# A change to a kernel

A Trainium2 kernel in Tile. Each change is traced through the code before it is run; then its result is given, and at the end why.

## The inputs

From the reference program:

~~~python
D_MODEL = 1024
BATCH = 1
SEQ = 512
DEPTH = 2
DEC_BATCH = 8
DEC_SEQ = 1
PAST_LEN = 2048
PAGE_SIZE = 128
N_A = DEPTH // 2
N_B = DEPTH - N_A
CONV_EXPAND = 2
D_CONV = CONV_EXPAND * D_MODEL
CONV_WIDTH = 3
N_HEADS = 16
HEAD_DIM = D_MODEL // N_HEADS
KV_HEADS = 4
GROUP = N_HEADS // KV_HEADS
D_ATTN = N_HEADS * HEAD_DIM
N_BRANCH = 3
CMP_STRIDE = 16
CMP_LEN = 2 * CMP_STRIDE
CMP_HIDDEN = HEAD_DIM
SEL_BLOCK = 64
SEL_TOPK = 16
WINDOW = 512
Q_BLOCK = 128
EPS = 1e-6
NEG = -1e30
FORCE = 1e9
SCALE = HEAD_DIM ** -0.5
kernel_name = 'yoco_shortconv_nsa_step'
_drawn_inputs = setup_inputs
def setup_inputs(seed: int = 0) -> dict:
    key = jax.random.key(seed)
    ks = jax.random.split(key, 20)
    n_pages = PAST_LEN // PAGE_SIZE
    n_used = DEC_BATCH * n_pages
    n_pool = n_used + max(1, n_used // 4)
    win_keep = min(WINDOW, PAST_LEN)
    def nrm(k, shape, scale):
        return jax.random.normal(k, shape, jnp.float32) * scale
    page_table = jax.random.permutation(ks[0], n_pool)[:n_used].reshape(DEC_BATCH, n_pages).astype(jnp.int32)
    return {
        'x_prompt': nrm(ks[1], (BATCH, SEQ, D_MODEL), 1.0),
        'x_sample': nrm(ks[2], (DEC_BATCH, DEC_SEQ, D_MODEL), 1.0),
        'cache_conv': nrm(ks[3], (N_A, DEC_BATCH, CONV_WIDTH - 1, D_CONV), 1.0),
        'cache_cmp_kv': nrm(ks[4], (n_pool, PAGE_SIZE, 2, KV_HEADS, HEAD_DIM), 1.0),
        'cache_sel_kv': nrm(ks[5], (n_pool, PAGE_SIZE, 2, KV_HEADS, HEAD_DIM), 1.0),
        'cache_win_kv': nrm(ks[6], (DEC_BATCH, win_keep, 2, KV_HEADS, HEAD_DIM), 1.0),
        'page_table': page_table,
        'norm_a': 1.0 + nrm(ks[7], (N_A, D_MODEL), 0.01),
        'conv_w_in': nrm(ks[8], (N_A, D_MODEL, 4 * D_CONV), D_MODEL ** -0.5),
        'conv_w': nrm(ks[9], (N_A, CONV_WIDTH, D_CONV), CONV_WIDTH ** -0.5),
        'conv_w_out': nrm(ks[10], (N_A, D_CONV, D_MODEL), D_CONV ** -0.5),
        'norm_kv': 1.0 + nrm(ks[11], (D_MODEL,), 0.01),
        'w_kv': nrm(ks[12], (D_MODEL, N_BRANCH * 2 * KV_HEADS * HEAD_DIM), D_MODEL ** -0.5),
        'cmp_pe': nrm(ks[13], (2, CMP_LEN, HEAD_DIM), 0.1),
        'cmp_w1': nrm(ks[14], (2, CMP_LEN * HEAD_DIM, CMP_HIDDEN), (CMP_LEN * HEAD_DIM) ** -0.5),
        'cmp_w2': nrm(ks[15], (2, CMP_HIDDEN, HEAD_DIM), CMP_HIDDEN ** -0.5),
        'norm_b': 1.0 + nrm(ks[16], (N_B, D_MODEL), 0.01),
        'w_qg': nrm(ks[17], (N_B, D_MODEL, 2 * D_ATTN + N_BRANCH * N_HEADS), D_MODEL ** -0.5),
        'w_o': nrm(ks[18], (N_B, D_ATTN, D_MODEL), D_ATTN ** -0.5),
        'norm_f': 1.0 + nrm(ks[19], (D_MODEL,), 0.01),
    }
def setup_inputs(seed=0):
    import zlib
    import numpy as np
    out = dict(_drawn_inputs(seed))
    spreads = {}
    factors = {'cache_cmp_kv': 2.849,
     'cache_sel_kv': 3.748,
     'norm_a': 3.998,
     'norm_kv': 28.914,
     'cmp_pe': 4.085,
     'norm_b': 8.0,
     'norm_f': 32.275}
    for name, (base, spread) in spreads.items():
        noise = np.random.default_rng([zlib.crc32(name.encode()), seed]).standard_normal(out[name].shape)
        drawn = base * np.exp(spread * noise) if base else spread * noise
        out[name] = __import__('jax').numpy.asarray(drawn.astype(out[name].dtype))
    for name, factor in factors.items():
        out[name] = (out[name] * factor).astype(out[name].dtype)
    return out
~~~

## The kernel

This version passes the check below. Parts that the changes do not touch are left out, as marked.

~~~python
from contextlib import ExitStack
import numpy as np
import concourse.bass as bass
import concourse.mybir as mybir
from concourse.masks import make_identity
F32 = mybir.dt.float32
F32R = mybir.dt.float32r
BF16 = mybir.dt.bfloat16
I32 = mybir.dt.int32
AF = mybir.ActivationFunctionType
ALU = mybir.AluOpType
AX = mybir.AxisListType
PSUM = bass.MemoryType.PSUM
DM = 1024
KT = 8
NT = 512
NS = 8
T = NT + NS
HT = T // 2
DC = 2048
EPS = 1e-6
SCALE = 0.125
NEG = -1e30
TOPK = 16
RK = 0.8
NR = 1
WN = 0
RV = 0.4
QORD = (0, 1, 2, 3)
RE = 0.8
FG = 2
SF = 2.0
WE = 13
CA = (1, 3)
TO = (4, 0, 1, 2, 3)
ZP = (0, 1, 2)
YP = (0, 1, 2)
SK = 1
PX = (1, 3, 5)
HV = ()
WL = 6
WJ = (1, 2, 4, 6)
CONSTS = (("grp", 128, 128), ("mem", 128, 30), ("mb", 128, 8), ("em", 128, 512), ("sel", 128, 32), ("mw", 128, 512),
          ("cm", 128, 128), ("lt", 128, 900))
NCONST = sum(c[2] for c in CONSTS)
def constants():
# ... lines 47 to 62 left out
    return np.ascontiguousarray(np.concatenate([np.asarray(c[nm], np.float32) for nm, _, _ in CONSTS], 1))
def dram(ap, offset, dims):
    return bass.AP(tensor=ap.tensor, offset=ap.offset + offset, ap=dims)
class Yoco:
    def __init__(self, tc, I, O):
        self.tc = tc
        self.nc = tc.nc
        self.I = I
        self.O = O
    at_ring = 0
    at_out = 0
    last_head = False
    n_raw = 0
    n_val = 0
    at_w = {}
    pr = None
    def split(self, hi, lo, src, scale=None):
        nc = self.nc
        if scale is None:
            nc.scalar.activation(hi, src, AF.Copy)
            nc.vector.tensor_tensor(lo, src, hi.bitcast(F32), op=ALU.subtract)
        else:
            nc.scalar.activation(hi, src, AF.Copy, scale=scale)
            nc.vector.scalar_tensor_tensor(lo, src, scale, hi.bitcast(F32), op0=ALU.mult, op1=ALU.subtract)
    def split_p(self, hi, lo, src):
        self.nc.scalar.activation(hi, src, AF.Copy)
        self.nc.gpsimd.tensor_tensor(lo, src, hi.bitcast(F32), op=ALU.subtract)
    def mm3(self, out, sh, sl, mh, ml, first, last):
        mm = self.nc.tensor.matmul
        mm(out, sh, mh, start=first, stop=False)
        mm(out, sl, mh, start=False, stop=False)
        mm(out, sh, ml, start=False, stop=last)
    def rsq(self, dst, src, n):
        nc = self.nc
        p = src.shape[0]
        nc.vector.tensor_scalar(dst, src, 1.0 / DM, EPS, op0=ALU.mult, op1=ALU.add)
        nc.gpsimd.tensor_tensor(dst, dst, self.mhalf[:p, :n], op=ALU.pow)
    def psum2(self):
        t = self.pm.tile([128, 2, 512], F32, name="mm", bufs=2)
        return t[:, :, 0:HT]
    def psum1(self):
        pool, name, bufs = self.ring[self.at_ring % len(self.ring)]
        self.at_ring += 1
        return pool.tile([128, 512], F32, name=name, bufs=bufs)
    def build(self):
        tc = self.tc
        self.left = lambda **k: tc.alloc_tile_pool(side="left", reuse_waits="tile", **k)
        self.right = lambda **k: tc.alloc_tile_pool(side="right", reuse_waits="tile", **k)
        self.ps = self.psum("ps")
# ... lines 112 to 115 left out
        self.OZS = self.hp.tile([128, KT, 40], F32R, name="OZS")
        self.hT = self.hp.tile([128, KT, T], F32, name="hT", tag="hT")
# ... lines 118 to 125 left out
        self.X16 = self.wp.tile([128, 2, KT, T], F32R, name="X16", tag="X16")
# ... lines 127 to 137 left out
        self.kvp = self.left(name="kvp", bufs=1)
        self.VN = self.slot("VN", [128, 256], F32, "kx3")
        self.nc.gpsimd.memset(self.VN, 0.0)
        self.at = self.right(name="at", bufs=1)
# ... lines 142 to 153 left out
    def psum(self, name):
        return self.tc.alloc_tile_pool(name=name, bufs=1, space=PSUM, reuse_waits="tile")
    def slot(self, name, shape, dtype, tag):
        return self.gp.tile(shape, dtype, name=name, tag=tag)
    @staticmethod
    def weave(*gens):
        live = list(gens)
        acc = {}
        while live:
            for gw in list(live):
                g, w = gw
                acc[g] = acc.get(g, 0) + w
                while acc[g] >= 1:
                    acc[g] -= 1
                    if next(g, "end") == "end":
                        live.remove(gw)
                        break
    @staticmethod
    def mix(main, side, rate):
        acc = 0
        for _ in main:
            acc += rate
            while acc >= 1:
                acc -= 1
                next(side, None)
    @staticmethod
    def drain(side):
        for _ in side:
            pass
    def conv_steps(self):
        for jp in range(8):
            yield from self.conv_pair(jp)
            self.win_copy(jp)
            if jp == 7:
                self.conv_out()
            if jp in WJ:
                self.wo_prep(WJ.index(jp))
            if jp % 2 == 1:
                yield from self.w_out(jp // 2)
    def sample_steps(self):
        yield from self.sample_keys()
        yield from self.sample_values()
    def after_x(self):
        st = ExitStack()
        for i in self.x_done:
            st.enter_context(self.tc.issue_after(i.ins))
        return st
    def compress_steps(self):
        with self.after_x():
            self.conv_setup()
            self.w1_prep()
        for b in range(NS):
            yield from self.compress_sample(b)
    def setup(self):
        nc = self.nc
        I = self.I
        keep = self.keep
        self.ident = keep.tile([128, 128], F32, name="ident")
        make_identity(nc, self.ident)
        self.ones = keep.tile([128, 1], F32, name="ones")
        nc.vector.memset(self.ones, 1.0)
        self.r_h = keep.tile([128, 5], F32, name="r_h")
        self.mhalf = keep.tile([128, 8], F32, name="mhalf")
        nc.vector.memset(self.mhalf, -0.5)
        self.ptrow = keep.tile([1, 128], I32, name="ptrow")
        nc.gpsimd.dma_start(self.ptrow, dram(I["page_table"], 0, [[128, 1], [1, 128]]))
        io = self.cp.tile([128, KT], I32, name="io")
        nc.gpsimd.iota(io, pattern=[[1, KT]], base=0, channel_multiplier=KT)
        nc.vector.tensor_scalar(io, io, 63, None, op0=ALU.bitwise_and)
        self.iof = self.cp.tile([128, KT], F32, name="iof")
        nc.vector.tensor_copy(self.iof, io)
        self.cidx = keep.tile([128, NS, KT], I32, name="cidx")
# ... lines 226 to 228 left out
        for i, names in enumerate(((("norm_a", 8), ("conv_w", 48)), (("norm_kv", 8), ("norm_b", 8), ("cmp_pe", 32)))):
            n = sum(cnt for _, cnt in names)
            rows = self.cp.tile([64, 128], F32, name="rows%d" % i)
            cols = keep.tile([128, n], F32, name="cols%d" % i)
# ... lines 233 to 240 left out
    def columns(self, i):
        nc = self.nc
        cols, rows = self.cols[i], self.colrows[i]
        n = cols.shape[1]
        ps = self.psum1()
        nc.tensor.transpose(ps[:, :n], rows[:n, :], self.ident[:n, :n])
        nc.vector.tensor_copy(cols, ps[:, :n])
    def chunk_index(self):
        nc = self.nc
        pt = self.cp.tile([NS, 16], I32, name="pt")
        nc.gpsimd.dma_start(pt, self.I["page_table"])
        ptf = self.cp.tile([NS, 16], F32, name="ptf")
        nc.vector.tensor_copy(ptf, pt)
        pte = self.cp.tile([NS, 16, 8], F32, name="pte")
# ... lines 255 to 260 left out
    def col(self, nm, i):
        return self.colat[nm, i]
    def x_load(self):
        nc = self.nc
        I = self.I
        r = self.keep.tile([128, 5], F32, name="r_x")
        nc.vector.memset(r, 0.0)
        xt = [None] * 5
        for t in (4, 0, 1, 2, 3):
            x = self.cw.tile([128, DM], F32, name="xin%d" % t, tag="G" if t < 3 else "Gp", bufs=3 if t < 3 else 2)
# ... lines 271 to 275 left out
        for t in (4, 0, 1, 2, 3):
            p = 128 if t < 4 else NS
            junk = self.cw.tile([128, DM], BF16, name="xjunk", tag="th", bufs=2)
# ... lines 279 to 283 left out
        R = self.KX[0][:, :T]
# ... lines 285 to 309 left out
    def row_bcast(self, dst, r):
        nc = self.nc
        ps = self.psum1()
        for t in range(4):
            nc.tensor.transpose(ps[:, t * 128:(t + 1) * 128], r[:, t:t + 1].to_broadcast([128, 128]), self.ident)
        nc.vector.tensor_copy(dst[:, :NT], ps)
        ps = self.psum1()
        nc.tensor.transpose(ps[:, :NS], r[:NS, 4:5].to_broadcast([NS, 128]), self.ident[:NS, :NS])
        nc.vector.tensor_copy(dst[:, NT:], ps[:, :NS])
    def wload(self, srcs, scale=None, n=256, split=None):
        return self.wsplit(self.wraw(srcs, n), scale, split)
    def wraw(self, srcs, n=256):
        nc = self.nc
        raw = self.wtile("wraw", [128, 2048], F32, NR)
        r3 = raw[:, :KT * n].rearrange("p (a n) -> p a n", n=n) if n <= 256 else \
            raw.rearrange("p (a n) -> p a n", n=n)
        for off, w, src in srcs:
            (nc.sync if self.wide else nc.scalar).dma_start(r3[:, :, off:off + w], src)
        return r3
    def wtile(self, name, shape, dtype, n):
        i = self.at_w.get(name, 0)
        m = n + 1 if self.wide and n < (2 if name == "wraw" else 4) else n
        i %= m
        self.at_w[name] = (i + 1) % m
        if i >= n:
            return self.wq.tile(shape, dtype, name=name + "x", bufs=1)
        return self.wp.tile(shape, dtype, name=name, bufs=n)
    def wsplit(self, r3, scale, split=None):
        n = r3.shape[2]
        half = r3.shape[1] // 2
# ... lines 340 to 353 left out
    def conv_setup(self):
        nc = self.nc
        I = self.I
# ... lines 357 to 359 left out
        self.cbase = self.cp.tile([128, 16, NS], F32, name="cbase")
        self.uo = self.cp.tile([128, 16, 10], F32, name="uo")
        ps = self.psum1()
        for f in range(2):
            cc = self.cw.tile([128, 2, 8, 64], F32, name="G", tag="G", bufs=3).rearrange("p a b n -> p (a b n)")
# ... lines 365 to 368 left out
        cct = xp.tile([128, 16, NS, 2], F32, name="cct", bufs=1)
        nc.vector.tensor_copy(cct, ps[:, :256].rearrange("p (j b r) -> p j b r", b=NS, r=2))
        tmp = xp.tile([128, 16, NS], F32, name="cbt", bufs=1)
# ... lines 372 to 376 left out
    def gslot(self, j):
        g = self.GR[j % 8 // 4]
        return g[:, j % 4, 0, :], g[:, j % 4, 1, :]
    def conv_pair(self, jp):
        nc = self.nc
        I = self.I
        X = self.X16
        KX = self.KX
# ... lines 385 to 430 left out
    def win_copy(self, b):
        with self.tc.issue_after(self.marker.ins):
            self.nc.scalar.dma_start(dram(self.O["win_kv_s"], b * 512 * 512, [[7 * 512, 73], [1, 7 * 512]]),
                                     dram(self.I["cache_win_kv"], b * 512 * 512 + 512, [[7 * 512, 73], [1, 7 * 512]]))
    def w_out(self, grp):
        nc = self.nc
        I = self.I
# ... lines 438 to 459 left out
        acc = self.KX[6][:, :T]
# ... lines 461 to 474 left out
    def conv_out(self):
        nc = self.nc
        I, O = self.I, self.O
# ... lines 478 to 487 left out
    def w1_prep(self):
        nc = self.nc
        I = self.I
        cp = self.cp
        r5 = []
        for c in range(2):
            raw = self.cw.tile([128, 2, 8, 64], F32, name="G", tag="G", bufs=3)
# ... lines 495 to 497 left out
        self.W1 = cp.tile([128, 2, 2, KT, 128], F32R, name="W1")
# ... lines 499 to 502 left out
        self.pbias = self.keep.tile([64, 2], F32, name="pbias")
        ps = self.psum1()
        for c in range(2):
            for f in range(2):
                for k in range(KT):
                    nc.tensor.matmul(ps[:64, c:c + 1], r5[c][:, f, k, :], self.col("cmp_pe", c * 16 + f * 8 + k),
                                     start=(f == 0 and k == 0), stop=(f == 1 and k == KT - 1))
        nc.vector.tensor_copy(self.pbias, ps[:64, :2])
        w2 = cp.tile([128, 2, 64], F32, name="w2raw")
        for d in range(2):
            nc.sync.dma_start(w2[d * 64:(d + 1) * 64], dram(I["cmp_w2"], 0, [[64, 64], [4096, 2], [1, 64]]))
        self.W2 = cp.tile([128, 2, 2, 2, 64], F32R, name="W2")
        for d in range(2):
            self.split(self.W2[:, 0, :, d, :], self.W2[:, 1, :, d, :], w2)
        self.KKd = nc.dram_tensor("kk_scratch", (4, 128, 2, 1024), F32, kind="Internal").ap()
        self.VTd = nc.dram_tensor("vt_scratch", (4, 128, 2, 512), F32, kind="Internal").ap()
        self.WOd = nc.dram_tensor("wo_scratch", (4, 128, 2, 2, 1024), F32, kind="Internal").ap()
        self.KCd = nc.dram_tensor("kc_scratch", (NS, 128, 2, 128), F32, kind="Internal").ap()
        self.VCd = nc.dram_tensor("vc_scratch", (NS, 128, 256), F32, kind="Internal").ap()
    def compress_sample(self, b):
# ... lines 523 to 525 left out
        acc = [self.ps.tile([128, 512], F32, name="acc0", bufs=1), self.ps.tile([128, 512], F32, name="acc1", bufs=1)]
        for kt in range(KT):
            G = cp.tile([128, 2, 8, 64], F32, name="G", tag="G", bufs=3)
            nc.gpsimd.indirect_dma_start(out=G.rearrange("p i c d -> p (i c d)"), out_offset=None, in_=table,
                                         in_offset=bass.IndirectOffsetOnAxis(ap=self.cidx[:, b, kt:kt + 1], axis=0))
            Gp = cp.tile([128, 8, 128], F32, name="Gp", tag="Gp", bufs=2)
# ... lines 532 to 537 left out
            for c in range(2):
# ... lines 539 to 541 left out
                th = cp.tile([128, 512], F32R, name="th", tag="th", bufs=2)
                tl = cp.tile([128, 512], F32R, name="tl", tag="tl", bufs=2)
# ... lines 544 to 549 left out
    def compress_tail(self, acc, c, n, b):
# ... lines 551 to 554 left out
        t = cp.tile([64, 512], F32, name="ct", bufs=1)
        t = t[:, :4 * n].rearrange("p (h n) -> p h n", h=4)
        nc.scalar.activation(t, a[64:128], AF.Copy)
        pre = cp.tile([64, 512], F32, name="cpre", bufs=1)
        p3 = pre[:, :4 * n].rearrange("p (h n) -> p h n", h=4)
# ... lines 560 to 563 left out
        HL = cp.tile([128, 512], F32R, name="chl", bufs=1)[:, :4 * n]
        nc.scalar.activation(HL[0:64], pre, AF.Copy)
        nc.vector.tensor_tensor(HL[64:128], pre, HL[0:64].bitcast(F32), op=ALU.subtract)
        ps = self.psum1()
        if c == 0:
# ... lines 569 to 574 left out
            else:
                kc = cp.tile([128, 2, 128], F32, name="kc", bufs=1)
                for o in range(2):
                    nc.scalar.activation(kc[o * 64:(o + 1) * 64],
                                         p3[o * 64:(o + 1) * 64].rearrange("p (a o) n -> p a o n", o=2)[:, :, o, :],
                                         AF.Copy)
                nc.sync.dma_start(self.KCd[b], kc)
        else:
# ... lines 583 to 586 left out
            if b is None:
                p3 = ps[:n, :256].rearrange("p (h d) -> p h d", d=64)
                self.split(self.VC[:, :, 0:64], self.VC[:, :, 64:128], p3)
            else:
                vc = cp.tile([128, 256], F32, name="vc", bufs=1)
                nc.vector.tensor_copy(vc, ps[:, :256])
                nc.sync.dma_start(self.VCd[b], vc)
    def kv_init(self):
        nc = self.nc
        self.SZ = self.slot("SZ", [128, KT, T], F32, "gr0")
        self.RB = self.slot("RB", [128, T], F32, "kx0")
        self.VC = self.slot("VC", [32, 4, 128], F32R, "kx1")
        self.KC = self.slot("KC", [128, 2, 4, 32], F32R, "kx2")
        XS = self.XS = self.slot("XS", [128, KT, 40], F32R, "kx5")
        self.gt = self.slot("gt", [128, 4, 48], F32, "kx6")
        self.KN = self.keep.tile([128, 2, 2, NS], F32, name="KN")
        self.fg = self.keep.tile([128, 3], F32, name="fg")
        self.CD = []
        nc.gpsimd.memset(self.OZS.bitcast(F32), 0.0)
        X = self.X16 = self.wp.tile([128, 2, KT, T], F32R, name="X16", tag="X16")
        for k in range(KT):
            self.split(X[:, 0, k, :], X[:, 1, k, :], self.hT[:, k, :])
        self.row_bcast(self.RB, self.r_h)
        nc.gpsimd.memset(XS.bitcast(F32), 0.0)
        nc.vector.tensor_copy(XS[:, :, 0:NS], X[:, 0, :, NT:].bitcast(F32))
        nc.vector.tensor_copy(XS[:, :, 32:40], X[:, 1, :, NT:].bitcast(F32))
    def h_store(self):
        nc = self.nc
        self.hd = nc.dram_tensor("h_scratch", (T, DM), F32, kind="Internal").ap()
        for t in range(5):
            p = 128 if t < 4 else NS
            for s in range(2):
# ... lines 619 to 621 left out
                ht = self.cw.tile([128, 512], F32, name="ht", tag="tl" if s else "th", bufs=2)
# ... lines 623 to 627 left out
                yield
    def kv_load(self, br, c):
        return self.wraw([(0, 256, dram(self.I["w_kv"], br * 512 + c * 256, [[1536, 128], [128 * 1536, KT], [1, 256]]))])
    def kv_work(self, br, c, wt):
        nc = self.nc
        O = self.O
        X = self.X16
        XS = self.XS
# ... lines 636 to 638 left out
        if br == 0:
            CD = self.cw.tile([128, 4, 256], F32, name="CD", tag="G", bufs=3)
            self.CD.append(CD)
        else:
            CD = self.kvp.tile([128, 4, 256], F32, name="kvt", bufs=2)
            self.kvt = CD
        for tp in range(2):
            ps2 = self.pm.tile([128, 2, 512], F32, name="mm", bufs=2)
# ... lines 647 to 660 left out
        ps = self.psum1()
# ... lines 662 to 665 left out
        kvs = self.keep.tile([NS, 256], F32, name="kvs", bufs=1)
# ... lines 667 to 683 left out
    def kv_first(self):
        for c in range(2):
            yield from self.kv_work(0, c, self.wsplit(self.kv_load(0, c), "norm_kv"))
    def prompt_compress(self):
        for c in range(2):
            yield from self.compress_prompt(self.CD[c], c)
# ... lines 690 to 708 left out
    def kv_prep(self, br, c, kvt):
        nc = self.nc
        if c == 0:
            for kvh in range(4):
                kd = self.kvp.tile([128, 4, 2, 64], F32, name="kd", bufs=1)
                nc.gpsimd.tensor_copy(kd, kvt[:, :, kvh * 64:kvh * 64 + 64][:, :, None, :].to_broadcast([128, 4, 2, 64]))
                yield
                ps = self.psum1()
                for t in range(4):
                    nc.tensor.transpose(ps[:, t * 128:(t + 1) * 128], kd[:, t].rearrange("p u d -> p (u d)"), self.ident)
                st = self.kvp.tile([128, 2, 512], F32R, name="st", bufs=2)
                self.split(st[:, 0], st[:, 1], ps)
                nc.gpsimd.dma_start(dram(self.KKd, kvh * 128 * 2048 + (2 - br) * 512, [[2048, 128], [1024, 2], [1, 512]]),
                                    st.bitcast(F32))
                yield
        else:
            for h2 in range(2):
                st = self.kvp.tile([128, 2, 512], F32R, name="st", bufs=2)
                s4 = st.rearrange("p h (t n) -> p h t n", t=4)
                self.split_p(s4[:, :, :, 0:64], s4[:, :, :, 64:128],
                             kvt[:, :, h2 * 128:(h2 + 1) * 128].rearrange("p t (h d) -> p h t d", h=2))
                nc.gpsimd.dma_start(dram(self.VTd, h2 * 2 * 128 * 1024 + (br - 1) * 512,
                                         [[1024, 128], [128 * 1024, 2], [1, 512]]), st.bitcast(F32))
                yield
    def compress_prompt(self, CD, c):
        nc = self.nc
        TP = [self.cw.tile([128, KT, 4, 32], F32R, name="TP%d" % s, tag="Gp", bufs=2) for s in range(2)]
        for hp in range(2):
            ps = self.psum1()
            for t in range(4):
                nc.tensor.transpose(ps[:, t * 128:(t + 1) * 128], CD[:, t, hp * 128:(hp + 1) * 128], self.ident)
            for h2 in range(2):
                v = ps[h2 * 64:(h2 + 1) * 64].rearrange("p (n k i) -> p i k n", k=KT, i=2)
                for i in range(2):
                    q = slice(i * 64, (i + 1) * 64)
                    self.split(TP[0][q, :, 2 * hp + h2, :], TP[1][q, :, 2 * hp + h2, :], v[:, i])
            yield
        acc = self.ps.tile([128, 512], F32, name="acc%d" % c, bufs=1)
        for kt in range(KT):
            self.mm3(acc[:, :128], self.W1[:, 0, c, kt], self.W1[:, 1, c, kt],
                     TP[0][:, kt].rearrange("p h n -> p (h n)"), TP[1][:, kt].rearrange("p h n -> p (h n)"),
                     kt == 0, kt == KT - 1)
        yield
        self.compress_tail(acc, c, 32, None)
        yield
    def product(self, wt, g2, m):
        X = self.X16
        ps = self.psum2()
        for k in range(KT):
            wh, wl = wt[k // 4]
            for half in range(2):
                s = slice(half * HT, (half + 1) * HT)
                self.mm3(ps[:m, half, :], wh[:, k % 4, g2 * 128:g2 * 128 + m], wl[:, k % 4, g2 * 128:g2 * 128 + m],
                         X[:, 0, k, s], X[:, 1, k, s], k == 0, k == KT - 1)
            if k % 2:
                yield
        return ps
    def qz_load(self, base, hp, gp):
        return self.wraw([(g * 128 + h2 * 64, 64,
                           dram(self.I["w_qg"], base + hp * 512 + h2 * 256 + gp * 128 + g * 64,
                                [[2096, 128], [128 * 2096, KT], [1, 64]]))
                          for g in range(2) for h2 in range(2)])
    def z_load(self, hp, gp):
        return self.qz_load(1072, hp, gp)
    def z_work(self, hp, gp, wt):
        nc = self.nc
        two = lambda ap: ap.rearrange("p (a n) -> p a n", a=2)
        for g2 in range(2):
            ps = yield from self.product(wt, g2, 128)
            z = self.SZ[:, hp * 4 + gp * 2 + g2, :]
            nc.vector.tensor_tensor(two(z), ps, two(self.RB), op=ALU.mult)
            nc.scalar.activation(z, z, AF.Silu)
    def q_steps(self):
        nc = self.nc
        I = self.I
        QA = self.hp.tile([128, 2, 4, NT], F32R, name="QA", tag="hT")
        QB = self.slot("QB", [128, 2, 4, NT], F32R, "gr1")
        self.QK = [QA[:, 0], QA[:, 1], QB[:, 0], QB[:, 1]]
        self.QS = self.keep.tile([128, KT, NS], F32, name="QS")
        two = lambda ap: ap.rearrange("p (a n) -> p a n", a=2)
        for hp in range(2):
            for gp in range(2):
                wt = self.wsplit(self.qz_load(0, hp, gp), "norm_b")
                for g2 in range(2):
# ... lines 793 to 797 left out
                    for h2 in range(2):
                        a = slice(h2 * 64, h2 * 64 + 64)
                        o = slice(64 - h2 * 64, 128 - h2 * 64)
                        QK = self.QK[hp * 2 + h2]
# ... lines 802 to 804 left out
        ps = yield from self.product(wt, 0, 48)
# ... lines 806 to 808 left out
        ps = self.psum1()
# ... lines 810 to 813 left out
        gs = self.keep.tile([NS, 48], F32, name="gs")
        nc.vector.tensor_copy(gs, ps[:NS, 192:240])
        gd = nc.dram_tensor("gate_scratch", (NS, 48), F32, kind="Internal").ap()
        nc.sync.dma_start(gd, gs)
        nc.sync.dma_start(self.fg, dram(gd, 0, [[3, 128], [1, 3]]))
    def load_consts(self, pool, names):
        o = 0
        for nm, p, w in CONSTS:
            if nm in names:
                t = self.cst[nm] = pool.tile([p, w], F32, name="c_" + nm)
                self.nc.sync.dma_start(t, dram(self.I["consts"], o, [[NCONST, p], [1, w]]))
            if nm == "lt":
                self.lt_at = o
            o += w
    def attention(self, side):
        self.px = self.psum("px")
        self.ring = [(self.ps, "tr", 2), (self.px, "tx", 2)]
        self.pr = self.left(name="pr", bufs=1)
        self.load_consts(self.pr, ("mw", "cm"))
        acc = 0
        out = None
        for _ in self.prompt_steps():
            if out is None and self.last_head:
                self.drain(side)
                self.at.release()
                self.ow = self.right(name="ow", bufs=1)
                out = self.out_steps()
# ... lines 841 to 850 left out
    def psum_s(self):
        return self.px.tile([128, 512], F32, name="s", bufs=2)
    def prompt_steps(self):
        tiles = [(kvh, qt) for kvh in range(4) for qt in QORD]
        prev = None
        self.done = []
        heads = {}
        ahead = self.prompt_head(0, heads)
        for i, (kvh, qt) in enumerate(tiles):
            if qt == QORD[0]:
                for _ in ahead:
                    yield
                self.last_head = kvh == 3
            elif qt == QORD[1] and kvh < 3:
                ahead = self.prompt_head(kvh + 1, heads)
            H = heads[kvh]
            P = []
            scores = self.prompt_scores(H, kvh, qt, P)
            if prev:
                acc = 0
                for k, _ in enumerate(self.prompt_values(*prev)):
                    acc += SF * 4 / (2 * tiles[i - 1][1] + 3)
                    while acc >= 1:
                        acc -= 1
                        next(scores, None)
                    if k % 2 and qt != QORD[0]:
                        next(ahead, None)
                    yield
            for _ in scores:
                yield
            prev = (heads[kvh], kvh, qt, P)
            yield
        yield from self.prompt_values(*prev)
    def prompt_head(self, kvh, heads):
        nc = self.nc
        at = self.pr
        KK = at.tile([128, 2, 1056], F32R, name="KK", bufs=2)
        VT = at.tile([128, 2, 4, 128], F32R, name="VT", bufs=2)
        heads[kvh] = (KK, VT)
        for s in range(2):
            nc.vector.tensor_copy(KK[:, s, 0:32], self.KC[:, s, kvh, :].bitcast(F32))
        nc.gpsimd.dma_start(KK[:, :, 32:].bitcast(F32), self.KKd[kvh])
        nc.gpsimd.dma_start(VT.rearrange("p b t d -> p b (t d)").bitcast(F32), self.VTd[kvh])
        yield
    def prompt_scores(self, H, kvh, qt, P):
        nc = self.nc
        at = self.pr
        KK = H[0]
        qs = slice(qt * 128, (qt + 1) * 128)
        W = 128 * (qt + 1)
        MW = self.cst["mw"][:, 512 - W:]
        CM = self.cst["cm"][:, qt * 32:qt * 32 + 32]
        QK = self.QK[kvh][:, :, qs]
        st = at.tile([128, 3, 4, 3], F32, name="pst", bufs=2)
        mx, l, f = st[:, 0], st[:, 1], st[:, 2]
        PC = at.tile([128, 4, 32], F32, name="PC", bufs=3)
        apart = qt in CA
        if apart:
            psc = self.psum1()
            for g in range(4):
                for s in range(2):
# ... lines 912 to 915 left out
        for g in range(4):
# ... lines 917 to 933 left out
            p = at.tile([128, 2, 384 + 128 * (qt % 2)], F32, name="pp%d" % (qt % 2), bufs=4)
# ... lines 935 to 947 left out
            if g % FG == FG - 1:
# ... lines 949 to 959 left out
                if last:
                    nc.vector.tensor_tensor(f[:, :, 0], f[:, :, 0], gates[:, :, 0], op=ALU.mult)
                    nc.gpsimd.tensor_tensor(PC, PC, f[:, :, 0:1].to_broadcast([128, 4, 32]), op=ALU.mult)
            if g == 3:
                P.append(PC)
            yield
    def prompt_values(self, H, kvh, qt, P):
        nc = self.nc
        at = self.pr
        hp, h2 = divmod(kvh, 2)
        qs = slice(qt * 128, (qt + 1) * 128)
        VT = H[1]
        blocks = []
        for b in range(2):
            for t in range(qt + 1):
                blocks.append(([P[g][:, b, t * 128:(t + 1) * 128] for g in range(4)], 128, VT[:, b, t]))
        blocks.append(([P[4][:, g, 0:31] for g in range(4)], 31, self.VC[:31, kvh]))
        acc = self.ps.tile([128, 512], F32, name="acc0", bufs=1)
        for i, (src, n, v) in enumerate(blocks):
            ps = self.psum1()
            for g in range(4):
                nc.tensor.transpose(ps[:n, g * 128:(g + 1) * 128], src[g], self.ident)
            ph = at.tile([128, 512], F32R, name="pth", bufs=3)
            pl = at.tile([128, 512], F32R, name="ptl", bufs=3)
            self.split(ph[:n], pl[:n], ps[:n])
            nc.tensor.matmul(acc, v, ph[:n], start=i == 0, stop=False)
            nc.tensor.matmul(acc, v, pl[:n], start=False, stop=i == len(blocks) - 1)
            yield
        a = slice(h2 * 64, h2 * 64 + 64)
        o = slice(64 - h2 * 64, 128 - h2 * 64)
        t1 = self.slot("ot", [128, 512], F32, "kx0")
        nc.scalar.activation(t1[a], acc[o], AF.Copy)
        nc.vector.tensor_tensor(t1[a], acc[a], t1[a], op=ALU.add)
        sz = self.SZ[a, hp * 4:hp * 4 + 4, qs]
        nc.gpsimd.tensor_tensor(sz, sz, t1[a].rearrange("p (g n) -> p g n", g=4), op=ALU.mult)
        if kvh == 3:
            self.done.append(qt)
    def sample_setup(self):
        self.cst = {}
        self.load_consts(self.at, ("grp", "mem", "mb", "em", "sel"))
        self.S = self.at.tile([128, 2704], F32, name="S")
    def raw_t(self):
        self.n_raw += 1
        if self.pr and self.n_raw % (3 + SK) >= 3:
            return self.pr.tile([128, 4, 256], F32, name="skv2", bufs=SK)
        return self.at.tile([128, 4, 256], F32, name="skv", bufs=3)
    def raw_v(self):
        self.n_val += 1
        if self.n_val % 3 == 0:
            return self.raw_t()
        return self.at.tile([128, 2, 512], F32, name="kt", bufs=4).rearrange("p a (b n) -> p (a b) n", b=2)
    def sample_keys(self):
        nc = self.nc
        at = self.at
        I = self.I
        cst = self.cst
        S = self.S
        raw_t = self.raw_t
        QF = at.tile([128, 2, 128], F32, name="QF")
        QZ = at.tile([128, 2, NS, 32], F32, name="QZ")
        sm = at.tile([128, 16], F32, name="sm")
        mb = at.tile([128, 32], F32, name="mblk")
# ... lines 1022 to 1025 left out
        for kvh in range(4):
# ... lines 1027 to 1030 left out
        for par in range(2):
            for hp in range(2):
                nc.vector.tensor_copy(QZ[:, hp].rearrange("p (j q) x -> p j q x", q=2)[:, :, par, par * 16:par * 16 + 16],
                                      QF[:, hp].rearrange("p (j q x) -> p j q x", q=2, x=16)[:, :, par])
        def scores(out, par, rhs, first, last):
            one = None
            for hp in (1, 0):
                for j in (3, 0, 1, 2):
                    with self.tc.issue_after(one.ins) if one else ExitStack():
                        m = nc.tensor.matmul(out[j * 32:j * 32 + 32], QZ[:, hp, 2 * j + par], rhs(j, hp),
                                             start=first and hp == 1, stop=last and hp == 0)
                    one = one or m
# ... lines 1043 to 1045 left out
        acc = self.ps.tile([128, 512], F32, name="acc1", bufs=1)
# ... lines 1047 to 1058 left out
        ps = self.psum1()
# ... lines 1060 to 1062 left out
        ps = self.psum1()
# ... lines 1064 to 1066 left out
        ps = self.psum1()
# ... lines 1068 to 1085 left out
        for br in range(2):
            base = 2056 * br
            for c in range(4 if br == 0 else 1):
                d = S[:, base + c * 512:base + (c + 1) * 512]
                acc = self.ps.tile([128, 512], F32, name="acc1", bufs=1)
                for par in range(2):
                    for half in range(2):
                        kt = []
                        for i in range(2):
                            raw = raw_t()
                            pair = at.tile([128, 2, 512], F32, name="kt", bufs=4)
# ... lines 1097 to 1139 left out
    def sample_values(self):
        nc = self.nc
        at = self.at
        cst = self.cst
        S = self.S
        raw_t = self.raw_t
        OS = at.tile([128, KT, NS], F32, name="OS")
        PT = at.tile([128, 22, 128], F32, name="PT")
# ... lines 1148 to 1160 left out
        for br in range(2):
# ... lines 1162 to 1166 left out
        acc = self.ps.tile([128, 512], F32, name="acc1", bufs=1)
        for par in range(2):
            def values(t, rhs, after=None):
                first = after
                for j in (3, 0, 1, 2):
                    with self.tc.issue_after(first.ins) if first else ExitStack():
                        m = nc.tensor.matmul(acc[j * 32:j * 32 + 32, par * 256:par * 256 + 256],
                                             PT[:, t, j * 32:j * 32 + 32], rhs(j),
                                             start=par == 0 and t == 20, stop=par == 1 and t == 18)
                    first = first or m
                return first
# ... lines 1178 to 1195 left out
        ps = self.ps.tile([128, 512], F32, name="acc1", bufs=1)
# ... lines 1197 to 1202 left out
        yield
    def pages(self, raw, at, n, kv):
        nc = self.nc
        _, vals = nc.values_load_multi_w_load_instructions(
            self.ptrow[0:1, at:at + n], engines=[mybir.EngineType.SP], min_val=0, max_val=159,
            skip_runtime_bounds_check_because="page numbers are rows of the pool")
        for pg, v in enumerate(vals):
            src = self.I["cache_sel_kv"][bass.ds(v, 1)].rearrange("a t c h d -> (a t) c (h d)")[:, kv, :]
            nc.sync.dma_start(raw[:, pg, :], src)
    def load_keys(self, raw, br, bs, pg):
        for i, b in enumerate(bs):
            r = raw[:, 2 * i:2 * i + 2]
            if br == 0:
                self.pages(r, b * 16 + pg, 2, 0)
            else:
                self.nc.sync.dma_start(r, dram(self.I["cache_win_kv"], (b * 512 + pg * 128) * 512,
                                               [[512, 128], [128 * 512, 2], [1, 256]]))
    def load_values(self, raw, br, par, pg):
        if br == 0:
            for j in range(4):
                self.pages(raw[:, j:j + 1], (2 * j + par) * 16 + pg, 1, 1)
        else:
            self.nc.sync.dma_start(raw, dram(self.I["cache_win_kv"], (par * 512 + pg * 128) * 512 + 256,
                                             [[512, 128], [2 * 512 * 512, 4], [1, 256]]))
    def psum_o(self):
        pool, name, bufs = ((self.ps, "acc1", 1), (self.px, "tx", 2), (self.px, "tx", 2))[self.at_out % 3]
        self.at_out += 1
        return pool.tile([128, 512], F32, name=name, bufs=bufs)
    def wo_prep(self, cc):
        raw = self.wtile("wraw", [128, 2048], F32, NR)
        r3 = raw.rearrange("p (a n) -> p a n", n=256)
        for hp in range(2):
            for h2 in range(2):
                self.nc.sync.dma_start(r3[h2 * 64:(h2 + 1) * 64, hp * 4:hp * 4 + 4, :],
                                       dram(self.I["w_o"], (hp * 512 + h2 * 256) * DM + cc * 256,
                                            [[DM, 64], [64 * DM, 4], [1, 256]]))
        for hp, parts in enumerate(self.wsplit(r3, None, self.split_p)):
            for s, x in enumerate(parts):
                self.nc.sync.dma_start(self.WOd[cc, :, s, hp], x.rearrange("p a n -> p (a n)").bitcast(F32))
    def out_steps(self):
        nc = self.nc
        I, O = self.I, self.O
        op = self.ow
        self.ring = [(self.ps, "tr", 2)]
        W = self.W = []
        spare = self.pr.tile([128, 2, 4, 128], F32R, name="VT", bufs=2)
        zs = self.pr.tile([128, 2, 1056], F32R, name="KK", bufs=2)
        nf = op.tile([128, DM], F32, name="nf")
        nc.sync.dma_start(nf, dram(I["norm_f"], 0, [[0, 128], [1, DM]]))
        for cc in range(4):
            w = self.hp.tile([128, 2, 2, 4, 256], F32R, name="wo0", tag="hT") if cc == 0 else \
                op.tile([128, 2, 2, 4, 256], F32R, name="wo", bufs=3)
            nc.sync.dma_start(w.rearrange("p s h g n -> p s h (g n)").bitcast(F32), self.WOd[cc])
            W.append((w[:, 0], w[:, 1]))
        for _ in range(WL):
            yield
        zl1 = self.pr.tile([128, 4, 256], F32R, name="skv2", bufs=SK)
        flat = lambda ap: ap.rearrange("p (k n) -> p k n", k=KT)
        Z = [(flat(zs[:, 0, :1024]), flat(zs[:, 1, :1024])),
             (flat(spare.rearrange("p b t d -> p (b t d)")), flat(zl1.rearrange("p a n -> p (a n)")))]
        iz = 0
        for t in TO:
            n = 128 if t < 4 else NS
            if t < 4:
# ... lines 1267 to 1269 left out
                iz += 1
                (self.split_p if t in ZP else self.split)(zh, zl, self.SZ[:, :, t * 128:(t + 1) * 128])
            y = op.tile([128, DM], F32, name="y", bufs=2)
            nc.sync.dma_start(y[:n], self.hd[t * 128:t * 128 + n])
            ss = op.tile([128, 5], F32, name="ss", bufs=2)
            for cc in range(4):
# ... lines 1276 to 1293 left out
                junk = op.tile([128, 256], BF16, name="yj", bufs=1)
# ... lines 1295 to 1306 left out
_OUTS = (("y_p", (1, 512, 1024)), ("y_s", (8, 1, 1024)), ("conv_p", (1, 1, 2, 2048)), ("conv_s", (1, 8, 2, 2048)),
# ... lines 1308 to 1310 left out
def kernel(**inputs):
# ... lines 1312 to 1318 left out
    for name, a in named.items():
        arrays[f"in_{name}"] = a
        I[name] = nc.dram_tensor(f"in_{name}", a.shape, mybir.dt.from_np(a.dtype), kind="ExternalInput").ap()
    for name, shape in _OUTS:
        O[name] = nc.dram_tensor(f"out_{name}", shape, F32, kind="ExternalOutput").ap()
# ... lines 1324 to 1328 left out
~~~

## The check

Each version is built for the chip and then run in the instruction-level simulator with its race detector on. The run must end, and the outputs must be finite and agree with the reference within bounds. A version can fail by a data race, a semaphore race, a deadlock, NaN or inf, wrong values, a read of memory that it has not written, or a refusal by the build. The simulator fills memory that was never written with NaN and refuses most reads of bytes that still belong to an earlier tile. Tile gives a tile its slot at its first write; tiles of one tag take their slots in the order in which the code first writes them, while other ready work may be reordered; a deadlock over slots is found when the kernel is built. The race detector takes semaphore waits and drains, with what follows from them, as order. Queue order serves between TensorE's matmuls and transposes, except in the row-tile case below; on another engine it does not order a compute instruction's write after an earlier compute instruction's read, whatever the distance. It also counts as data races, when nothing orders them, two engines on one PSUM bank and 32-partition quadrant, reads included; two matmuls from different row tiles of one tiling mode into one bank and quadrant; and two Pool instructions in which different Q7 cores both read or both write the same 16 partitions, the cores being counted from each operand's start partition. A wait on an engine's compute instruction covers its earlier compute instructions. Most reads of SBUF or PSUM bytes last written under another tensor's name are refused, padding included.

## Change 1, to the kernel above

~~~diff
--- before.py
+++ after.py
@@ -36,6 +36,7 @@
 ZP = (0, 1, 2)
 YP = (0, 1, 2)
 SK = 1
+PTB = 4
 PX = (1, 3, 5)
 HV = ()
 WL = 6
@@ -74,6 +75,7 @@
     last_head = False
     n_raw = 0
     n_val = 0
+    n_pb = 0
     at_w = {}
     pr = None
     def split(self, hi, lo, src, scale=None):
@@ -515,7 +517,7 @@
         for d in range(2):
             self.split(self.W2[:, 0, :, d, :], self.W2[:, 1, :, d, :], w2)
         self.KKd = nc.dram_tensor("kk_scratch", (4, 128, 2, 1024), F32, kind="Internal").ap()
-        self.VTd = nc.dram_tensor("vt_scratch", (4, 128, 2, 512), F32, kind="Internal").ap()
+        self.VTd = nc.dram_tensor("vt_scratch", (128, 2, 1024), F32, kind="Internal").ap()
         self.WOd = nc.dram_tensor("wo_scratch", (4, 128, 2, 2, 1024), F32, kind="Internal").ap()
         self.KCd = nc.dram_tensor("kc_scratch", (NS, 128, 2, 128), F32, kind="Internal").ap()
         self.VCd = nc.dram_tensor("vc_scratch", (NS, 128, 256), F32, kind="Internal").ap()
@@ -586,7 +588,9 @@
                                      start=s == 0, stop=s == 1)
             if b is None:
                 p3 = ps[:n, :256].rearrange("p (h d) -> p h d", d=64)
-                self.split(self.VC[:, :, 0:64], self.VC[:, :, 64:128], p3)
+                nc.vector.tensor_copy(self.VC[0:32], p3)
+                for o in range(1, 4):
+                    nc.gpsimd.tensor_copy(self.VC[o * 32:o * 32 + 32], self.VC[0:32])
             else:
                 vc = cp.tile([128, 256], F32, name="vc", bufs=1)
                 nc.vector.tensor_copy(vc, ps[:, :256])
@@ -595,7 +599,7 @@
         nc = self.nc
         self.SZ = self.slot("SZ", [128, KT, T], F32, "gr0")
         self.RB = self.slot("RB", [128, T], F32, "kx0")
-        self.VC = self.slot("VC", [32, 4, 128], F32R, "kx1")
+        self.VC = self.slot("VC", [128, 4, 64], F32, "kx1")
         self.KC = self.slot("KC", [128, 2, 4, 32], F32R, "kx2")
         XS = self.XS = self.slot("XS", [128, KT, 40], F32R, "kx5")
         self.gt = self.slot("gt", [128, 4, 48], F32, "kx6")
@@ -722,14 +726,8 @@
                                     st.bitcast(F32))
                 yield
         else:
-            for h2 in range(2):
-                st = self.kvp.tile([128, 2, 512], F32R, name="st", bufs=2)
-                s4 = st.rearrange("p h (t n) -> p h t n", t=4)
-                self.split_p(s4[:, :, :, 0:64], s4[:, :, :, 64:128],
-                             kvt[:, :, h2 * 128:(h2 + 1) * 128].rearrange("p t (h d) -> p h t d", h=2))
-                nc.gpsimd.dma_start(dram(self.VTd, h2 * 2 * 128 * 1024 + (br - 1) * 512,
-                                         [[1024, 128], [128 * 1024, 2], [1, 512]]), st.bitcast(F32))
-                yield
+            nc.gpsimd.dma_start(self.VTd[:, br - 1], kvt.rearrange("p t n -> p (t n)"))
+            yield
     def compress_prompt(self, CD, c):
         nc = self.nc
         TP = [self.cw.tile([128, KT, 4, 32], F32R, name="TP%d" % s, tag="Gp", bufs=2) for s in range(2)]
@@ -830,6 +828,9 @@
         self.ring = [(self.ps, "tr", 2), (self.px, "tx", 2)]
         self.pr = self.left(name="pr", bufs=1)
         self.load_consts(self.pr, ("mw", "cm"))
+        self.PB = [self.slot("pb0", [128, 512], F32, "kx4"), self.pr.tile([128, 512], F32, name="pb1")]
+        for t in self.PB:
+            self.nc.gpsimd.memset(t, 0.0)
         acc = 0
         out = None
         for _ in self.prompt_steps():
@@ -885,17 +886,18 @@
         nc = self.nc
         at = self.pr
         KK = at.tile([128, 2, 1056], F32R, name="KK", bufs=2)
-        VT = at.tile([128, 2, 4, 128], F32R, name="VT", bufs=2)
-        heads[kvh] = (KK, VT)
+        heads[kvh] = KK
+        if kvh == 0:
+            self.VA = at.tile([128, 2, 4, 256], F32, name="VA")
+            nc.gpsimd.dma_start(self.VA.rearrange("p b t n -> p b (t n)"), self.VTd)
         for s in range(2):
             nc.vector.tensor_copy(KK[:, s, 0:32], self.KC[:, s, kvh, :].bitcast(F32))
         nc.gpsimd.dma_start(KK[:, :, 32:].bitcast(F32), self.KKd[kvh])
-        nc.gpsimd.dma_start(VT.rearrange("p b t d -> p b (t d)").bitcast(F32), self.VTd[kvh])
         yield
     def prompt_scores(self, H, kvh, qt, P):
         nc = self.nc
         at = self.pr
-        KK = H[0]
+        KK = H
         qs = slice(qt * 128, (qt + 1) * 128)
         W = 128 * (qt + 1)
         MW = self.cst["mw"][:, 512 - W:]
@@ -968,23 +970,50 @@
         at = self.pr
         hp, h2 = divmod(kvh, 2)
         qs = slice(qt * 128, (qt + 1) * 128)
-        VT = H[1]
-        blocks = []
-        for b in range(2):
-            for t in range(qt + 1):
-                blocks.append(([P[g][:, b, t * 128:(t + 1) * 128] for g in range(4)], 128, VT[:, b, t]))
-        blocks.append(([P[4][:, g, 0:31] for g in range(4)], 31, self.VC[:31, kvh]))
+        d = slice(kvh * 64, kvh * 64 + 64)
         acc = self.ps.tile([128, 512], F32, name="acc0", bufs=1)
-        for i, (src, n, v) in enumerate(blocks):
-            ps = self.psum1()
-            for g in range(4):
-                nc.tensor.transpose(ps[:n, g * 128:(g + 1) * 128], src[g], self.ident)
-            ph = at.tile([128, 512], F32R, name="pth", bufs=3)
-            pl = at.tile([128, 512], F32R, name="ptl", bufs=3)
-            self.split(ph[:n], pl[:n], ps[:n])
-            nc.tensor.matmul(acc, v, ph[:n], start=i == 0, stop=False)
-            nc.tensor.matmul(acc, v, pl[:n], start=False, stop=i == len(blocks) - 1)
-            yield
+        ready = []
+        def burst(last):
+            first = None
+            todo = [(self.VA[:, b, t, d], pt[:, b], b, slice(0, 512), t == 0, last and t == qt - 1)
+                    for t, pt in reversed(ready) for b in (1, 0)]
+            if last and qt:
+                todo[2:2] = [(self.VC[:, kvh], pb[:, b * 256:b * 256 + 256], b, slice(b * 256, b * 256 + 256), False, False)
+                             for b in (1, 0)]
+            elif last:
+                todo = [todo[0], (self.VC[:, kvh], pb, 1, slice(0, 512), False, True), todo[1][:5] + (True,)]
+            for v, x, b, c, start, stop in todo:
+                with self.tc.issue_after(first.ins) if first else ExitStack():
+                    m = nc.tensor.matmul(acc[b * 64:b * 64 + 64, c], v, x, start=start, stop=stop)
+                first = first or m
+            ready.clear()
+        for t in range(qt + 1):
+            pt = at.tile([128, 2, 512], F32, name="pt", bufs=PTB)
+            for b in range(2):
+                ps = self.psum1()
+                for g in range(4):
+                    nc.tensor.transpose(ps[:, g * 128:(g + 1) * 128], P[g][:, b, t * 128:(t + 1) * 128], self.ident)
+                if b:
+                    nc.vector.tensor_copy(pt[:, b], ps)
+                else:
+                    nc.scalar.activation(pt[:, b], ps, AF.Copy)
+                yield
+            ready.append((t, pt))
+            if t == qt - 2:
+                burst(False)
+        ps = self.psum1()
+        nc.tensor.transpose(ps[:, :128], P[4].rearrange("p g n -> p (g n)"), self.ident)
+        self.n_pb += 1
+        pb = self.PB[self.n_pb % 2]
+        for g in range(4):
+            r = slice(g * 32, g * 32 + 32)
+            c = slice(g * 128, g * 128 + 128)
+            if g % 2:
+                nc.vector.tensor_copy(pb[r, c], ps[r, :128])
+            else:
+                nc.scalar.activation(pb[r, c], ps[r, :128], AF.Copy)
+        burst(True)
+        yield
         a = slice(h2 * 64, h2 * 64 + 64)
         o = slice(64 - h2 * 64, 128 - h2 * 64)
         t1 = self.slot("ot", [128, 512], F32, "kx0")
@@ -1245,7 +1274,7 @@
         op = self.ow
         self.ring = [(self.ps, "tr", 2)]
         W = self.W = []
-        spare = self.pr.tile([128, 2, 4, 128], F32R, name="VT", bufs=2)
+        spare = self.pr.tile([128, 2, 512], F32R, name="pt", bufs=PTB)
         zs = self.pr.tile([128, 2, 1056], F32R, name="KK", bufs=2)
         nf = op.tile([128, DM], F32, name="nf")
         nc.sync.dma_start(nf, dram(I["norm_f"], 0, [[0, 128], [1, DM]]))
@@ -1259,7 +1288,7 @@
         zl1 = self.pr.tile([128, 4, 256], F32R, name="skv2", bufs=SK)
         flat = lambda ap: ap.rearrange("p (k n) -> p k n", k=KT)
         Z = [(flat(zs[:, 0, :1024]), flat(zs[:, 1, :1024])),
-             (flat(spare.rearrange("p b t d -> p (b t d)")), flat(zl1.rearrange("p a n -> p (a n)")))]
+             (flat(spare.rearrange("p b n -> p (b n)")), flat(zl1.rearrange("p a n -> p (a n)")))]
         iz = 0
         for t in TO:
             n = 128 if t < 4 else NS
~~~

### Trace

1. The diff in order.
 - `PTB = 4` and `n_pb = 0` are added.
 - `VTd` goes from (4,128,2,512) to (128,2,1024).
 - In `compress_tail`, VC gets a plain copy into partitions 0-31 and three Pool copies to 32-127. The slot becomes [128,4,64] F32 in tag kx1.
 - `kv_prep` for c=1 becomes one DMA of `kvt` into `VTd[:, br - 1]`, with no split and no `st`.
 - `attention` makes `self.PB`: pb0 in tag kx4, pb1 in pool pr, both zeroed by Pool.
 - `prompt_head` drops VT and loads `VA` once. `prompt_scores` takes `KK = H`.
 - `prompt_values` now transposes into `pt` (4 buffers) and issues matmuls in bursts into acc0, in two 64-partition halves.
 - `out_steps` takes `spare` from tag pt.

2. `VTd` layout. For br=1 and 2 the store fills plane br-1, 1024 floats per partition, ordered (t, n) with n = kvh*64+d. The load views VA [128,2,4,256] as "p b (t n)", 2×1024 floats. The slice `self.VA[:, b, t, d]` with d = kvh*64..+64 is then token row t*128+p of that head. The old second plane index was also br-1, matching `P[g][:, b]`. The layout holds.

3. VC. `p3` is [32,4,64] with n = 32, and `self.VC[0:32]` is [32,4,64], so the shapes agree. The three Pool copies each read partitions 0-31 starting at 0, so the same cores read the same partitions. Their writes go to 32-63, 64-95 and 96-127, which are disjoint. All 128 rows are written under the name VC before any burst reads them. This closes.

4. Does column 31 of the compressed probabilities now matter? `P[4].rearrange("p g n -> p (g n)")` has all 32 columns per head, where the old code read 0:31. The printed scaling `tensor_tensor(PC, PC, ...)` spans all 32 columns, but the lines that first write PC and the mask contents are left out. This remains open, and the verdict does not rest on it.

5. PB. The transpose puts head g in partitions g*32..g*32+31 of `ps[:, :128]`. The copies put them at `pb[r, c]` with c = g*128..+128, a block-diagonal matrix. Other blocks stay zero from the memset, and every later use rewrites only the same diagonal blocks. ScalarE takes g=0,2 and VectorE g=1,3, so they read different quadrants of the bank, which the Trainium skill's PSUM page allows. VC repeated four times times this matrix gives each head its own compressed sum. This closes. The users of tag kx4 before this point are partly left out.

6. Operand legality. Stationary `VA[:, b, t, d]` is [128,64] F32, moving `pt[:, b]` is [128,512] F32, and the output is `acc[b*64:b*64+64, c]`, at start partition 0 or 64 and within one bank. K is 128 for all, so there is one row tile and two column tiles on disjoint partitions. The compressed matmul also has K=128. `acc[a]` + `acc[o]` in the tail adds the b=0 and b=1 halves, so VC split by columns (b=0 to columns 0-255, b=1 to 256-511) is counted once. Legal.

7. Space. Pool pr gains VA 8 KiB, pt 16 KiB and pb1 2 KiB, and loses VT 8 KiB, pth 6 KiB and ptl 6 KiB: net +6 KiB. The total cannot be formed from the printed lines.

8. Order inside a burst, qt=0. The condition `t == qt - 2` is never met. At `burst(True)`, ready = [0]; `todo` is (t=0,b=1,start), then VC into partitions 64-127 over 512 columns, then (t=0,b=0,start, stop). Each half starts with its start matmul. Correct.

9. qt=1, by hand. t runs 0, 1, and `t == -1` never holds, so ready = [(0),(1)] at `burst(True)`. The list is `for t, pt in reversed(ready) for b in (1, 0)` with `start = t == 0`:
 - (t=1,b=1,start False), (t=1,b=0,start False);
 - inserted at index 2: VC b=1 and VC b=0, start False;
 - (t=0,b=1,start True, stop True), (t=0,b=0,start True, stop True).
 Could anything place the t=0 matmuls first? `issue_after(first.ins)` only puts all later ones behind t=1,b=1, and writes to the same acc bytes keep their traced order.

10. What does the late start do? By the Trainium skill's PSUM page, a matmul with the first flag clears the bits over its bank and quadrants and overwrites its outputs. The t=0 matmuls cover all 512 columns of partitions 64-127 and 0-63. So everything t=1 and VC put there is replaced, and acc holds only V[0]·P[0]. The diagonal key block and the compressed branch are lost for query tile 1, for every kvh.

11. qt=2: `burst(False)` comes at t=0 with ready=[0], which starts correctly. The last burst has t=2, VC, then t=1, with no start. Correct.

12. qt=3: `burst(False)` comes at t=1 with ready=[0,1]. Reversed, it issues t=1 without start, then t=0 with start, so block 1's share is lost. The last burst adds t=3, VC and t=2. Query tile 3 is therefore wrong too.

13. Is the first unstarted matmul itself refused? At qt=1 the acc0 bank holds qt=0's finished sums with bits set, so t=1 adds onto an earlier tile's finite values. Under a strict rule that add could be reported as a read of another tile's bytes. The simulator follows the written bits, and the sum is discarded by the t=0 start, so no such byte reaches an output. A refusal is possible but not shown by the code.

14. The rest. Tag pt in `out_steps` has [128,2,512] of four bytes in both uses. The new transposes and copies share ring tiles guarded by Tile. `H` is now the bare KK, used only by `prompt_scores`. No race stands out.

15. Forecast: the certain fault is the reversed burst, with `start` tied to t == 0. It drops finite contributions from query tiles 1 and 3 on every schedule, and `y_p` should disagree far beyond rounding. A refusal of the unstarted accumulate ranks second, and space third.

Verdict before the run: it gives wrong values (chance of passing: 4 in 100).

### Result

The version read memory that it had not written, or went out of bounds.

~~~text
RuntimeError: Attempt to read data for psum tensor acc0_11389 (id: 457) accessed memory that's potentially conflicting with
  - acc0_11200 (line 974, 
~~~

## Trying a fix

Steps 9, 12 and 13 found it. Line 974 is the acc tile of `prompt_values`; there `acc0_11200` is the earlier tile. The unstarted matmul into `acc0_11389` reads its bytes. The cut message omits the rest. The flag must follow the first issued block, `qt % 2`.

~~~diff
--- before.py
+++ after.py
@@ -976,5 +976,5 @@
         def burst(last):
             first = None
-            todo = [(self.VA[:, b, t, d], pt[:, b], b, slice(0, 512), t == 0, last and t == qt - 1)
+            todo = [(self.VA[:, b, t, d], pt[:, b], b, slice(0, 512), t == qt % 2, last and t == qt - 1)
                     for t, pt in reversed(ready) for b in (1, 0)]
             if last and qt:
~~~

The first blocks issued are 0, 1, 0, 1 for qt 0 to 3, so each half's first matmul now starts over all 512 columns, and no later one does; the final block still stops. Order, tiles and space are unchanged. The refusal may have hidden a later fault: column 31 of the compressed probabilities now enters through `pb`, and its mask is not printed. It is likely masked to zero, so passing is favoured. Chance of passing: 80 in 100.

The patched version passed the check.

The run confirms that the flag was the whole obstacle to passing; the patched version was not run on a chip. The patch cures the fault in both bursts that opened unflagged, at qt=1 and qt=3, adds no order and gives up no part of the change. The forecast's "likely masked to zero" is a guess at left-out lines, and the pass does not show why column 31 is harmless.

## Why change 1 failed

The deciding rule is the accumulate rule of the Trainium skill's PSUM page: an unflagged matmul adds where the written-bits are set, so it reads what lies there. The check refuses bytes of an earlier tile. Before the change, `start=i == 0` tied the flag to issue order.

A chip would be harmed (not run): by that page, the late start overwrites earlier contributions.

The trace in hindsight. Steps 8 to 12 found the defective lines, and their arithmetic holds. Step 13 went wrong: "A refusal is possible but not shown by the code". It used "The simulator follows the written bits, and the sum is discarded" to argue that no such byte matters. The written bits argue the other way: the step itself notes that they are set, so the add must read bytes of the previous tile. The check refuses that read when it happens, whether or not the result is later overwritten.

The printed code showed this beforehand: `acc0` with `bufs=1`, a new tile per `prompt_values`, and `start` False on the first matmul at qt=1. Step 15 then ranked the wrong sums of query tiles 1 and 3 above the refusal, though outputs are compared only after a run that ends. The points left open in steps 4, 5 and 7 did not fail: the patched version keeps those lines and passes.

To carry over. When a change reorders an accumulation group, check that the first matmul issued into each bank and quadrant carries the start flag. Where it does not, the bits are set and the bytes there still belong to an earlier tile, expect the refused read of those bytes before any comparison of values.
